# A change to a kernel

A Trainium2 kernel in Tile. Each change is traced through the code before it is run; then its result is given, and at the end why.

## The inputs

From the reference program:

~~~python
D_MODEL = 2048
BATCH = 1
SEQ = 256
DEPTH = 1
GLA_HEADS = 4
GLA_DK = 256
GLA_DV = 512
GLA_GATE_RANK = 16
GLA_TAU = 16.0
GLA_CHUNK = 64
GLA_QK = GLA_HEADS * GLA_DK
GLA_VW = GLA_HEADS * GLA_DV
DIL_PATTERNS = ((128, 1), (512, 4), (2048, 16))
DIL_GROUPS = len(DIL_PATTERNS)
DIL_HEADS = 8
DIL_HEAD_DIM = 128
DIL_BLOCK = 128
DIL_W = DIL_GROUPS * DIL_HEADS * DIL_HEAD_DIM
DIL_OUT = DIL_HEADS * DIL_HEAD_DIM
ROPE_THETA = 10000.0
IN_SPLITS = (GLA_QK, GLA_QK, GLA_VW, GLA_VW, GLA_GATE_RANK, DIL_W, DIL_W, DIL_W, D_MODEL, D_MODEL)
IN_WIDTH = 2 * GLA_QK + 2 * GLA_VW + GLA_GATE_RANK + 3 * DIL_W + 2 * D_MODEL
VALUE_SEGMENTS = (2, 7)
D_FF = 5632
N_MOD = 9
LN_EPS = 1e-5
DN_ALPHA = (2.0 * DEPTH) ** 0.25
DN_BETA = (8.0 * DEPTH) ** -0.25
kernel_name = "hybrid_gla_dilated_macaron_deepnorm_adaln"
_drawn_inputs = setup_inputs
def setup_inputs(seed: int = 0) -> dict:
    key = jax.random.key(seed)
    ks = jax.random.split(key, 24)
    f32 = jnp.float32
    nrm = lambda k, shape, s: jax.random.normal(k, shape, f32) * s
    col_scale = jnp.concatenate([jnp.full((w,), DN_BETA if i in VALUE_SEGMENTS else 1.0, f32)
                                 for i, w in enumerate(IN_SPLITS)])
    return {
        "x": nrm(ks[0], (BATCH, SEQ, D_MODEL), 1.0),
        "c": nrm(ks[1], (BATCH, D_MODEL), 1.0),
        "positions": jnp.broadcast_to(jnp.arange(SEQ, dtype=jnp.int32), (BATCH, SEQ)),
        "w_ada": nrm(ks[2], (DEPTH, D_MODEL, N_MOD * D_MODEL), D_MODEL ** -0.5),
        "b_ada": nrm(ks[3], (DEPTH, N_MOD * D_MODEL), 0.02),
        "ln1_g": 1.0 + nrm(ks[4], (DEPTH, D_MODEL), 0.02),
        "ln1_b": nrm(ks[5], (DEPTH, D_MODEL), 0.02),
        "w_ffn1_gu": nrm(ks[6], (DEPTH, D_MODEL, 2 * D_FF), D_MODEL ** -0.5),
        "w_ffn1_down": nrm(ks[7], (DEPTH, D_FF, D_MODEL), DN_BETA * D_FF ** -0.5),
        "w_in": nrm(ks[8], (DEPTH, D_MODEL, IN_WIDTH), D_MODEL ** -0.5) * col_scale,
        "w_alpha2": nrm(ks[9], (DEPTH, GLA_GATE_RANK, GLA_QK), GLA_GATE_RANK ** -0.5),
        "b_alpha": nrm(ks[10], (DEPTH, GLA_QK), 0.1),
        "gla_norm_g": 1.0 + nrm(ks[11], (DEPTH, GLA_HEADS, GLA_DV), 0.02),
        "w_branch_a": nrm(ks[12], (DEPTH, GLA_VW, D_MODEL), GLA_VW ** -0.5),
        "w_branch_b": nrm(ks[13], (DEPTH, DIL_OUT, D_MODEL), DIL_OUT ** -0.5),
        "w_out": nrm(ks[14], (DEPTH, D_MODEL, D_MODEL), DN_BETA * D_MODEL ** -0.5),
        "ln2_g": 1.0 + nrm(ks[15], (DEPTH, D_MODEL), 0.02),
        "ln2_b": nrm(ks[16], (DEPTH, D_MODEL), 0.02),
        "w_ffn2_gu": nrm(ks[17], (DEPTH, D_MODEL, 2 * D_FF), D_MODEL ** -0.5),
        "w_ffn2_down": nrm(ks[18], (DEPTH, D_FF, D_MODEL), DN_BETA * D_FF ** -0.5),
        "ln3_g": 1.0 + nrm(ks[19], (DEPTH, D_MODEL), 0.02),
        "ln3_b": nrm(ks[20], (DEPTH, D_MODEL), 0.02),
    }
def setup_inputs(seed=0):
    import zlib
    import numpy as np
    out = dict(_drawn_inputs(seed))
    spreads = {}
    factors = {'b_ada': 3.454,
     'ln1_g': 2.757,
     'b_alpha': 5.171,
     'gla_norm_g': 27.678,
     'ln2_g': 2.719,
     'ln2_b': 2.883,
     'ln3_g': 8.53,
     'ln3_b': 8.379,
     'ln1_b': 3.301}
    for name, (base, spread) in spreads.items():
        noise = np.random.default_rng([zlib.crc32(name.encode()), seed]).standard_normal(out[name].shape)
        drawn = base * np.exp(spread * noise) if base else spread * noise
        out[name] = __import__('jax').numpy.asarray(drawn.astype(out[name].dtype))
    for name, factor in factors.items():
        out[name] = (out[name] * factor).astype(out[name].dtype)
    return out
~~~

## The kernel

This version passes the check below.

~~~python
import math
from contextlib import ExitStack
import numpy as np
import concourse.bass as bass
import concourse.tile as tile
from concourse import mybir
from concourse._compat import with_exitstack
F32 = mybir.dt.float32
F32R = mybir.dt.float32r
I32 = mybir.dt.int32
AF = mybir.ActivationFunctionType
ALU = mybir.AluOpType
P = 128
D = 2048
S = 256
NT = 2
KD = D // P
DFF = 5632
NC5 = 512
G = 4
H = 2
EPS = 1e-5
ALPHA = 2.0 ** 0.25
HD = 128
MASKED = -1.0e30
OFF_GQ, OFF_GK, OFF_GV, OFF_GR, OFF_LR = 0, 1024, 2048, 4096, 6144
OFF_DQ, OFF_DK, OFF_DV = 6160, 6160 + 3072, 6160 + 6144
OFF_GA = 6160 + 9216
OFF_GB = OFF_GA + 2048
C_TRI, C_M, C_RST, C_FRQ = 0, 128, 128 + 768, 128 + 768 + 256
C_END = C_FRQ + 64
def constants():
    ident = np.eye(P, dtype=np.float32)
    c = np.zeros((P, C_END), np.float32)
    i = np.arange(P)
    c[:, C_TRI:C_TRI + P] = i[:, None] <= i[None, :]
    q, k = (i + P)[:, None], np.arange(2 * P)[None, :]
    for g, (w, r) in enumerate(((128, 1), (512, 4), (2048, 16))):
        ok = (k <= q) & (q - k <= w) & ((q - k) % r == 0)
        c[:, C_M + g * 2 * P:C_M + (g + 1) * 2 * P] = np.where(ok, 0.0, MASKED)
    c[:, C_RST:C_RST + S] = (np.arange(S) % 64 != 0)[None, :]
    c[:, C_FRQ:C_FRQ + 64] = (10000.0 ** (-np.arange(64) / 64)).astype(np.float32)[None, :]
    return ident, c
SA = 3
RAW = 3
class Flow:
    def __init__(self):
        self.tasks = []
        self.idle = []
    def spawn(self, gen):
        t = [gen, 0]
        self.tasks.append(t)
        self._one(t)
    def _one(self, t):
        try:
            t[1] = (next(t[0]) or 1) - 1
        except StopIteration:
            self.tasks.remove(t)
    def step(self):
        for t in list(self.tasks):
            if t in self.tasks:
                if t[1]:
                    t[1] -= 1
                else:
                    self._one(t)
    def until(self, cond):
        n = 0
        while not cond():
            self.step()
            for f in self.idle:
                f()
            n += 1
            assert n < 5000, "side work never ready"
class Count:
    def __init__(self, n):
        self.n = n
    def take(self, k=1):
        while self.n < k:
            yield
        self.n -= k
    def give(self, k=1):
        self.n += k
class Lhs:
    def __init__(self, flow):
        self.flow, self.tiles, self.ready = flow, {}, set()
    def get(self, k, t):
        key = (k // 4, t)
        if key not in self.ready:
            self.flow.until(lambda: key in self.ready)
        b = self.tiles[k // 4]
        return b[:, 0, k % 4, t * P:(t + 1) * P], b[:, 1, k % 4, t * P:(t + 1) * P]
class Item:
    def __init__(self, w, r0, c0):
        self.w, self.r0, self.c0, self.raw, self.wh = w, r0, c0, None, {}
class Unit:
    def __init__(self, item, j, ts, chunk, first, last):
        self.item, self.j, self.ts, self.chunk, self.first, self.last = item, j, ts, chunk, first, last
        self.ve = 0
@with_exitstack
def layer(ctx, tc, a):
    nc = tc.nc
    pool = lambda n, b, **k: ctx.enter_context(tc.tile_pool(name=n, bufs=b, **k))
    cst = pool("cst", 1)
    st = pool("stream", 3)
    bp = pool("blocks", 13)
    sp = pool("small", 8)
    tp = pool("tiny", 2)
    pa = pool("pacc", 4, space=bass.MemoryType.PSUM)
    pm = pool("pmisc", 4, space=bass.MemoryType.PSUM)
    dr = pool("dram", 1, space=bass.MemoryType.DRAM)
    ctx.enter_context(tc.manual_schedule())
    V, A_, T = nc.vector, nc.scalar, nc.tensor
    fl = Flow()
    n_sml, n_mps, n_acc = Count(8), Count(4), Count(4)
    def blk(shape, dt=F32, name="blk"):
        return bp.tile(shape, dt, tag="blk", name=name)
    def sml(shape=(P, NC5), dt=F32, name="sml"):
        yield from n_sml.take()
        return sp.tile(list(shape), dt, tag="sml", name=name)
    def mps(shape=(P, NC5)):
        yield from n_mps.take()
        return pm.tile(list(shape), F32, tag="mps", name="mps")
    items, units = [], []
    class Chunk:
        def __init__(self, w, r0, c0, nk, lhs, done, k0=0, head=False, tail=False):
            self.lhs, self.done, self.k0, self.ps = lhs, done, k0, None
            its = [Item(w, r0 + g * G * P, c0) for g in range(nk // G)]
            items.extend(its)
            seq = []
            both = tuple(range(NT))
            n = len(its)
            gs = list(range(n))
            if head:
                seq += [(g, j, (t,)) for t in both for g in gs[:2] for j in range(2)]
                gs = gs[2:]
            mid = gs[:-2] if tail else gs
            seq += [(g, j, both) for g in mid for j in range(2)]
            if tail:
                seq += [(g, j, (t,)) for t in both for g in gs[-2:] for j in range(2)]
            for g, j, ts in seq:
                u = Unit(its[g], j, ts, self, g == 0 and j == 0, g == n - 1 and j == 1)
                u.k = k0 + g * G + j * H
                units.append(u)
    def load(it):
        it.raw = st.tile([P, G, NC5], F32, tag="raw", name="raw", bufs=RAW)
        nc.sync.dma_start(it.raw, it.w[it.r0:it.r0 + G * P, it.c0:it.c0 + NC5].rearrange("(k p) n -> p k n", p=P))
    def split(u):
        it, j = u.item, u.j
        if j in it.wh:
            return
        r = it.raw[:, j * H:(j + 1) * H]
        wh = st.tile([P, H, NC5], F32R, tag="wh", name="wh", bufs=SA + 1)
        A_.copy(wh, r)
        wl = st.tile([P, H, NC5], F32R, tag="wl", name="wl", bufs=SA + 1)
        (nc.gpsimd if u.ve else V).tensor_sub(wl, r, wh.bitcast(F32))
        it.wh[j] = wh, wl
        if len(it.wh) == G // H:
            next_load()
    def mm3(ps, xh, xl, wh, wl, first, last):
        T.matmul(ps, lhsT=xh, rhs=wh, start=first, stop=False)
        T.matmul(ps, lhsT=xh, rhs=wl, start=False, stop=False)
        T.matmul(ps, lhsT=xl, rhs=wh, start=False, stop=last)
    def emit(u):
        c, it = u.chunk, u.item
        if c.ps is None:
            fl.until(lambda: n_acc.n >= NT)
            n_acc.n -= NT
            c.ps = [pa.tile([P, NC5], F32, tag="acc", name="acc") for _ in range(NT)]
        wh, wl = it.wh[u.j]
        lhs = {(i, t): c.lhs.get(u.k + i, t) for t in u.ts for i in range(H)}
        for t in u.ts:
            for i in range(H):
                xh, xl = lhs[i, t]
                mm3(c.ps[t], xh, xl, wh[:, i], wl[:, i], u.first and i == 0, u.last and i == H - 1)
        if u.last:
            for t in u.ts:
                fl.spawn(c.done(t, c.ps[t]))
    w_ada, b_ada = a["w_ada"][0], a["b_ada"][0]
    rw = lambda v: v.rearrange("(t p) -> t p", p=P)
    rows2 = sp.tile([88, P], F32, tag="sml", name="rows2")
    ident = cst.tile([P, P], F32, name="ident")
    rowc = sp.tile([KD, P], F32, tag="sml", name="rowc")
    nc.sync.dma_start(rowc, rw(a["c"][0]))
    nc.sync.dma_start(ident, a["ident"])
    A_.dma_start(rows2[0:16], rw(b_ada[P * P:]))
    A_.dma_start(rows2[16:32], rw(a["ln1_g"][0]))
    A_.dma_start(rows2[32:48], rw(a["ln1_b"][0]))
    A_.dma_start(rows2[48:64], rw(a["ln2_g"][0]))
    A_.dma_start(rows2[64:80], rw(a["ln2_b"][0]))
    A_.dma_start(rows2[80:88], rw(a["b_alpha"][0]))
    rows1 = sp.tile([P, P], F32, tag="sml", name="rows1")
    A_.dma_start(rows1, rw(b_ada[0:P * P]))
    ones = cst.tile([P, 1], F32, name="ones")
    V.memset(ones, 1.0)
    onesm = cst.tile([P, P], F32, name="onesm")
    V.memset(onesm, 1.0)
    eps = cst.tile([P, 1], F32, name="eps")
    V.memset(eps, EPS)
    pcol = pm.tile([P, NC5], F32, tag="mps", name="pcol")
    T.transpose(pcol[:, 0:KD], rowc, ident[0:KD, 0:KD])
    cact = cst.tile([P, KD], F32, name="cact")
    A_.activation(cact, pcol[:, 0:KD], AF.Silu)
    pcol2 = pm.tile([P, NC5], F32, tag="mps", name="pcol2")
    T.transpose(pcol2[:, 0:88], rows2, ident[0:88, 0:88])
    cols2 = cst.tile([P, 88], F32, name="cols2")
    A_.copy(cols2, pcol2[:, 0:88])
    pcol1 = pm.tile([P, NC5], F32, tag="mps", name="pcol1")
    T.transpose(pcol1[:, 0:P], rows1, ident)
    cols1 = cst.tile([P, P], F32, name="cols1")
    A_.copy(cols1, pcol1[:, 0:P])
    bcol = lambda m: cols1[:, m * 16:(m + 1) * 16] if m < 8 else cols2[:, 0:16]
    lng = {1: (cols2[:, 16:32], cols2[:, 32:48]), 2: (cols2[:, 48:64], cols2[:, 64:80])}
    balpha = cols2[:, 80:88]
    modc = {m: cst.tile([P, KD], F32, name=f"mod{m}") for m in (0, 1, 3, 4, 6, 7)}
    gates, have = {}, set()
    PLUS1 = (1, 4, 7)
    pieces = [(m, q) for q in range(4) for m in (1, 0)] + [(m, q) for m in (2, 4, 3, 7, 6, 5, 8) for q in range(4)]
    BIG = 8
    ada_loads = [(i, g0, 4) for i in range(BIG) for g0 in range(0, KD, 4)]
    ada_loads += [(i, g0, 2) for i in range(BIG, len(pieces)) for g0 in range(0, KD, 2)]
    started = []
    ada = dict(load=0, n=0, held=0, tiles={})
    def ada_load():
        if ada["load"] == len(ada_loads):
            return
        if ada["load"] == 8 and not started:
            ada["held"] += 1
            return
        i, g0, n = ada_loads[ada["load"]]
        m, q = pieces[i]
        if n == 4:
            t = blk([P, 4, NC5], name="abig")
        else:
            t = st.tile([P, 2, NC5], F32, tag="araw", name="araw", bufs=3)
        c0 = m * D + q * NC5
        nc.sync.dma_start(t, w_ada[g0 * P:(g0 + n) * P, c0:c0 + NC5].rearrange("(k p) n -> p k n", p=P))
        ada["tiles"][i, g0] = t
        ada["load"] += 1
    def ada_reduce(m, q, parts, wait):
        if wait:
            yield wait
        ps = yield from mps()
        if m in modc:
            for j in range(4):
                for i, pt in enumerate(parts):
                    T.matmul(ps[:, j:j + 1], lhsT=pt[:, j * P:(j + 1) * P], rhs=ones,
                             start=i == 0, stop=i == len(parts) - 1)
            n_sml.give(len(parts) - 1)
            yield
            b = bcol(m)[:, 4 * q:4 * q + 4]
            o = modc[m][:, 4 * q:4 * q + 4]
            if m in PLUS1:
                V.scalar_tensor_tensor(o, ps[:, 0:4], 1.0, b, op0=ALU.add, op1=ALU.add)
            else:
                V.tensor_add(o, ps[:, 0:4], b)
        else:
            T.matmul(ps, lhsT=onesm, rhs=parts[0], start=True, stop=True)
            yield
            if m not in gates:
                gates[m] = blk([P, D], name="gate")
            A_.activation(gates[m][:, q * NC5:(q + 1) * NC5], ps, AF.Copy, scale=1.0 if m == 5 else 0.5)
        n_mps.give()
        have.add((m, q))
    def ada_run():
        def prep(i):
            if i >= len(pieces):
                return None
            m, q = pieces[i]
            part = sp.tile([P, NC5], F32, tag="part", name="part", bufs=2)
            if m not in modc:
                V.memset(part, 0.0)
                nc.gpsimd.dma_start(part[0:1], b_ada[None, m * D + q * NC5:m * D + (q + 1) * NC5])
            return part
        part = prep(0)
        for i, (m, q) in enumerate(pieces):
            parts = [part]
            if i < BIG:
                part2 = yield from sml(name="part2")
                parts.append(part2)
            for k in range(KD):
                if k == 8:
                    nxt = prep(i + 1)
                n = 4 if i < BIG else 2
                w = ada["tiles"][i, k - k % n][:, k % n]
                pt = parts[k % len(parts)]
                if k < len(parts) and m in modc:
                    V.tensor_scalar(pt, w, cact[:, k:k + 1], None, op0=ALU.mult)
                else:
                    V.scalar_tensor_tensor(pt, w, cact[:, k:k + 1], pt, op0=ALU.mult, op1=ALU.add)
                if k % n == n - 1:
                    ada_load()
                ada["n"] += 1
                if k == KD - 1:
                    fl.spawn(ada_reduce(m, q, parts, 2 if started else 0))
                    part = nxt
                yield
    def put_split(lhs, kg, t, src, ve=None):
        if kg not in lhs.tiles:
            lhs.tiles[kg] = blk([P, 2, 4, S], F32R, name="lhs")
        b = lhs.tiles[kg]
        hs = b[:, 0, :, t * P:(t + 1) * P]
        A_.copy(hs, src)
        (ve or V).tensor_sub(b[:, 1, :, t * P:(t + 1) * P], src, hs.bitcast(F32))
        lhs.ready.add((kg, t))
    def transpose4(ps, src, c0):
        for j in range(4):
            T.transpose(ps[:, j], src[:, c0 + j * P:c0 + (j + 1) * P], ident)
    def modulate(ps, xm, scale, shift, k0, act):
        for j in range(4):
            k = k0 + j
            if act:
                A_.activation(xm[:, j], ps[:, j], AF.Identity, bias=shift[:, k:k + 1], scale=scale[:, k:k + 1])
            else:
                V.tensor_scalar(xm[:, j], ps[:, j], scale[:, k:k + 1], shift[:, k:k + 1], op0=ALU.mult, op1=ALU.add)
    def brow_load(v, name):
        t = blk([P, D], name=name)
        nc.gpsimd.dma_start(t, v[None, :].to_broadcast([P, D]))
        return t
    class Norm:
        def __init__(self):
            self.sts = [tp.tile([P, 4, 6], F32, tag=f"bst{t}", name="bst", bufs=1) for t in range(NT)]
            self.n = [0, 0]
        def piece(self, t, n):
            V.bn_stats(self.sts[t][:, n], xs[t][:, n * NC5:(n + 1) * NC5])
            self.n[t] += 1
        def finish(self, t):
            mv = tp.tile([P, 2], F32, tag="mv", name="mv")
            V.bn_aggr(mv, self.sts[t].rearrange("p a b -> p (a b)"))
            rs = tp.tile([P, 1], F32, tag="rs", name="rs")
            A_.activation(rs, mv[:, 1:2], AF.Sqrt, bias=eps)
            V.reciprocal(rs, rs)
            nm = tp.tile([P, 1], F32, tag="nm", name="nm")
            V.scalar_tensor_tensor(nm, mv[:, 0:1], -1.0, rs, op0=ALU.mult, op1=ALU.mult)
            for q in range(4):
                sl = slice(q * NC5, (q + 1) * NC5)
                if q % 2:
                    A_.activation(xs[t][:, sl], xs[t][:, sl], AF.Identity, bias=nm, scale=rs)
                else:
                    V.tensor_scalar(xs[t][:, sl], xs[t][:, sl], mv[:, 0:1], rs, op0=ALU.subtract, op1=ALU.mult)
    xs = [None, None]
    def ln_to(i, X, scm, shm, after):
        gc, bc = lng[i]
        gs = cst.tile([P, KD], F32, name=f"gs{i}")
        bs = cst.tile([P, KD], F32, name=f"bs{i}")
        left = [NT]
        def gen(norm, t):
            if t == 0:
                while not all((m, q) in have for m in (scm, shm) for q in range(4)):
                    yield
                V.tensor_mul(gs, gc, modc[scm])
                V.tensor_mul(bs, bc, modc[scm])
                V.tensor_add(bs, bs, modc[shm])
            norm.finish(t)
            if t == 0:
                yield 4
            for q in range(4):
                ps = yield from mps([P, 4, P])
                transpose4(ps, xs[t], q * NC5)
                xm = yield from sml([P, 4, P], name="xm")
                modulate(ps, xm, gs, bs, 4 * q, (q + t) % 2)
                n_mps.give()
                put_split(X, q, t, xm)
                n_sml.give()
            left[0] -= 1
            if not left[0]:
                yield 2
                yield from after()
        return gen
    def affine(i, t, gb, bb, then=None):
        for q in range(4):
            sl = slice(q * NC5, (q + 1) * NC5)
            V.tensor_mul(xs[t][:, sl], xs[t][:, sl], gb[:, sl])
            V.tensor_add(xs[t][:, sl], xs[t][:, sl], bb[:, sl])
            if then:
                then(t, sl)
            yield
    def tok_to_lhs(src, lhs, kg, t, wait=1):
        yield wait
        ps = yield from mps([P, 4, P])
        transpose4(ps, src, 0)
        yield
        put_split(lhs, kg, t, ps)
        n_mps.give()
    def ffn(w_gu, w_dn, X, gm, ln, norm, pieced):
        f = [None, None]
        folded = set()
        downs = {0: 0, 1: 0, 2: 0}
        partial = {}
        def gate_sink(c, sg):
            def done(t, ps):
                s = yield from sml(name="sg")
                sg[t] = s
                A_.activation(s, ps, AF.Silu)
                n_acc.give()
            return done
        def up_tail(t, sg, hT, kg):
            s = sg[t]
            yield from tok_to_lhs(s, hT, kg, t)
            n_sml.give()
        def up_sink(c, sg, hT, kg):
            def done(t, ps):
                V.tensor_mul(sg[t], sg[t], ps)
                n_acc.give()
                yield from up_tail(t, sg, hT, kg)
            return done
        def pieced_sink(c, e, q, sg, hT, kg):
            def done(t, ps):
                if q == 0 and (c, e, t) == (c, 0, 0):
                    partial[c] = blk([P, 2, NT, NC5], name="part8")
                p = partial[c][:, e, t]
                if q == 0:
                    A_.copy(p, ps)
                    n_acc.give()
                    return
                if q < 3:
                    V.tensor_add(p, p, ps)
                    n_acc.give()
                    return
                if e == 0:
                    s = yield from sml(name="sg")
                    sg[t] = s
                    V.tensor_add(s, p, ps)
                    n_acc.give()
                    A_.activation(s, s, AF.Silu)
                else:
                    V.tensor_add(p, p, ps)
                    n_acc.give()
                    V.tensor_mul(sg[t], sg[t], p)
                    yield from up_tail(t, sg, hT, kg)
            return done
        def fold():
            while not all((gm, q) in have for q in range(4)):
                yield
            for n in range(4):
                sl = slice(n * NC5, (n + 1) * NC5)
                for t in range(NT):
                    V.tensor_mul(f[t][:, sl], f[t][:, sl], gates[gm][:, sl])
                    yield
                    V.scalar_tensor_tensor(xs[t][:, sl], xs[t][:, sl], ALPHA, f[t][:, sl], op0=ALU.mult, op1=ALU.add)
                    folded.add((t, n))
                    yield
        def down_sink(pi, n):
            sl = slice(n * NC5, (n + 1) * NC5)
            def done(t, ps):
                if pi == 0:
                    if f[t] is None:
                        f[t] = blk([P, D], name="f")
                    A_.copy(f[t][:, sl], ps)
                    n_acc.give()
                elif pi == 1:
                    V.tensor_add(f[t][:, sl], f[t][:, sl], ps)
                    n_acc.give()
                    downs[1] += 1
                    if downs[1] == 8:
                        yield 2
                        yield from fold()
                else:
                    while (t, n) not in folded:
                        yield
                    tmp = yield from sml(name="res")
                    V.tensor_mul(tmp, ps, gates[gm][:, sl])
                    n_acc.give()
                    V.tensor_add(xs[t][:, sl], xs[t][:, sl], tmp)
                    n_sml.give()
                    norm.piece(t, n)
                    if n == 3:
                        yield from ln(norm, t)
            return done
        for pi, part in enumerate(((0, 1, 2, 3), (4, 5, 6, 7), (8, 9, 10))):
            hT = Lhs(fl)
            if pi == 0 and pieced:
                sgs = {c: [None, None] for c in part}
                for q in range(4):
                    for c in part:
                        for e in range(2):
                            Chunk(w_gu, q * NC5, e * DFF + c * NC5, 4, X,
                                  pieced_sink(c, e, q, sgs[c], hT, c), k0=4 * q)
            else:
                for c in part:
                    sg = [None, None]
                    kg = c - part[0]
                    Chunk(w_gu, 0, c * NC5, KD, X, gate_sink(c, sg), head=pi == 0 and c == 0)
                    Chunk(w_gu, 0, DFF + c * NC5, KD, X, up_sink(c, sg, hT, kg))
            for n in range(4):
                Chunk(w_dn, part[0] * NC5, n * NC5, 4 * len(part), hT, down_sink(pi, n), tail=pi == 2 and n == 3)
    x_in = a["x"][0]
    xs[:] = [blk([P, D], name=f"x{t}") for t in range(NT)]
    X1 = Lhs(fl)
    def x_loads(q):
        for t in range(NT):
            nc.sync.dma_start(xs[t][:, q * NC5:(q + 1) * NC5], x_in[t * P:(t + 1) * P, q * NC5:(q + 1) * NC5])
    def x1_groups():
        for q in range(4):
            while not ((0, q) in have and (1, q) in have):
                yield
            for t in range(NT):
                ps = yield from mps([P, 4, P])
                transpose4(ps, xs[t], q * NC5)
                xm = yield from sml([P, 4, P], name="xm")
                modulate(ps, xm, modc[1], modc[0], 4 * q, t)
                n_mps.give()
                put_split(X1, q, t, xm)
                n_sml.give()
    X2, X3 = Lhs(fl), Lhs(fl)
    spill = [dr.tile([P, D], F32, name=f"spill{t}") for t in range(NT)]
    def after1():
        gb = brow_load(a["ln1_g"][0], "lng")
        bb = brow_load(a["ln1_b"][0], "lnb")
        yield 3
        for t in range(NT):
            yield from affine(1, t, gb, bb)
            nc.gpsimd.dma_start(spill[t], xs[t])
    norm1 = Norm()
    ffn(a["w_ffn1_gu"][0], a["w_ffn1_down"][0], X1, 2, ln_to(1, X2, 4, 3, after1), norm1, True)
    for u in units[2:64:3]:
        u.ve = 1
    n1 = len(units)
    w_in = a["w_in"][0]
    consts = cst.tile([P, C_END], F32, name="consts")
    def win(c0, done, **k):
        Chunk(w_in, 0, c0, KD, X2, done, **k)
    cosf = cst.tile([P, NT, 64], F32, name="cosf")
    sinf = cst.tile([P, NT, 2, 64], F32, name="sinf")
    def rope_tables():
        posi = cst.tile([P, NT], I32, name="posi")
        nc.gpsimd.dma_start(posi, a["positions"][0].rearrange("(t p) -> p t", p=P))
        yield 3
        posf = cst.tile([P, NT], F32, name="posf")
        V.tensor_copy(posf, posi)
        TWO_PI = 2 * math.pi
        c1 = 6.28125
        c2 = math.floor((TWO_PI - c1) * 2.0 ** 17) / 2.0 ** 17
        c3 = math.floor((TWO_PI - c1 - c2) * 2.0 ** 26) / 2.0 ** 26
        c4 = TWO_PI - c1 - c2 - c3
        MAGIC = 1.5 * 2.0 ** 23
        PIL = 3.1415925
        for t in range(NT):
            akk = yield from sml([P, 2, 64], name="akk")
            ang, kk = akk[:, 0], akk[:, 1]
            V.tensor_scalar(ang, consts[:, C_FRQ:C_FRQ + 64], posf[:, t:t + 1], None, op0=ALU.mult)
            V.tensor_scalar(kk, ang, 1.0 / TWO_PI, MAGIC, op0=ALU.mult, op1=ALU.add)
            V.tensor_scalar(kk, kk, MAGIC, None, op0=ALU.subtract)
            for cc in (c1, c2, c3, c4):
                V.scalar_tensor_tensor(ang, kk, -cc, ang, op0=ALU.mult, op1=ALU.add)
            V.tensor_scalar(ang, ang, -PIL, PIL, op0=ALU.max, op1=ALU.min)
            yield
            A_.activation(sinf[:, t, 1], ang, AF.Sin)
            yield
            V.tensor_scalar(sinf[:, t, 0], sinf[:, t, 1], -1.0, None, op0=ALU.mult)
            V.tensor_scalar(kk, ang, math.pi / 2, -TWO_PI, op0=ALU.is_gt, op1=ALU.mult)
            V.scalar_tensor_tensor(ang, ang, math.pi / 2, kk, op0=ALU.add, op1=ALU.add)
            V.tensor_scalar(ang, ang, -PIL, PIL, op0=ALU.max, op1=ALU.min)
            yield
            A_.activation(cosf[:, t], ang, AF.Sin)
            n_sml.give()
            yield
    dec = {}
    def decays():
        nc.gpsimd.dma_start(consts, a["consts"])
        wlr = yield from sml([P, KD, 16], name="wlr")
        nc.gpsimd.dma_start(wlr, w_in[:, OFF_LR:OFF_LR + 16].rearrange("(k p) n -> p k n", p=P))
        wal = blk([16, 1024], F32, name="wal")
        nc.gpsimd.dma_start(wal, a["w_alpha2"][0])
        yield 3
        wlrh = yield from sml([P, KD, 16], F32R, name="wlrh")
        wlrl = yield from sml([P, KD, 16], F32R, name="wlrl")
        A_.copy(wlrh, wlr)
        V.tensor_sub(wlrl, wlr, wlrh.bitcast(F32))
        lrT = yield from sml([16, S], name="lrT")
        while len(X2.ready) < 8:
            yield
        for t in range(NT):
            ps = yield from mps()
            for k in range(KD):
                xh, xl = X2.get(k, t)
                mm3(ps[:, 0:16], xh, xl, wlrh[:, k], wlrl[:, k], k == 0, k == KD - 1)
            yield
            lr = tp.tile([P, 16], F32, tag="lr", name="lr", bufs=2)
            V.tensor_copy(lr, ps[:, 0:16])
            n_mps.give()
            yield
            ps2 = yield from mps()
            T.transpose(ps2[0:16, 0:P], lr, ident)
            yield
            V.tensor_copy(lrT[:, t * P:(t + 1) * P], ps2[0:16, 0:P])
            n_mps.give()
        n_sml.give(3)
        eb = blk([P, 8, S], name="eb")
        einv = blk([P, 8, S], name="einv")
        eend = blk([P, 8, S], name="eend")
        dec.update(eb=eb, einv=einv, eend=eend)
        yield
        for f2 in range(4):
            ps = yield from mps([P, 2, S])
            for j in range(2):
                f = 2 * f2 + j
                T.matmul(ps[:, j], lhsT=wal[:, f * P:(f + 1) * P], rhs=lrT, start=True, stop=True)
            yield
            for j in range(2):
                f = 2 * f2 + j
                A_.activation(eend[:, f], ps[:, j], AF.Abs, bias=balpha[:, f:f + 1])
                V.tensor_scalar(einv[:, f], ps[:, j], balpha[:, f:f + 1], 0.0, op0=ALU.add, op1=ALU.min)
            n_mps.give()
        n_sml.give()
        h4 = [slice(0, 4), slice(4, 8)]
        for h in h4:
            A_.activation(eend[:, h], eend[:, h], AF.Exp, scale=-1.0)
            yield
        for h in h4:
            A_.activation(eend[:, h], eend[:, h], AF.Ln, bias=1.0)
            yield
        eb4 = eb.rearrange("p f (c s) -> p (f c) s", s=64)
        ee4 = eend.rearrange("p f (c s) -> p (f c) s", s=64)
        for h in h4:
            V.tensor_sub(einv[:, h], einv[:, h], eend[:, h])
            yield
        for f in range(8):
            V.tensor_tensor_scan(eb[:, f], consts[:, C_RST:C_RST + S], einv[:, f], 0.0, op0=ALU.mult, op1=ALU.add)
            yield
        for h in h4:
            hh = slice(h.start * 4, h.stop * 4)
            V.tensor_sub(ee4[:, hh], eb4[:, hh, 63:64].to_broadcast([P, 16, 64]), eb4[:, hh])
            yield
            A_.activation(einv[:, h], eb[:, h], AF.Exp, scale=-1.0 / 16)
            yield
            A_.activation(eend[:, h], eend[:, h], AF.Exp, scale=1.0 / 16)
            yield
            A_.activation(eb[:, h], eb[:, h], AF.Exp, scale=1.0 / 16)
            yield
            dec[h.start // 4] = True
    tri = consts[:, C_TRI:C_TRI + P].bitcast(I32)
    oaT = Lhs(fl)
    gla = [dict() for _ in range(2)]
    def tok_T(src, t, ps_of, dst):
        s = yield from sml(name="tt")
        A_.copy(s, src)
        n_acc.give()
        yield
        ps = yield from mps([P, 4, P])
        transpose4(ps, s, 0)
        n_sml.give()
        yield
        dst(t, ps)
        n_mps.give()
    def q_sink(pr):
        def done(t, src):
            g = gla[pr]
            if t == 0:
                qk = blk([P, 2, 4, S], name="gqk")
                g["qd"], g["a23"] = qk[:, 0], qk[:, 1]
                g["kk"] = blk([P, 4, 4, 2, 64], name="gkk")
            def put(t, ps):
                V.scalar_tensor_tensor(g["qd"][:, :, t * P:(t + 1) * P], ps, 1.0 / 16,
                                       dec["eb"][:, 4 * pr:4 * pr + 4, t * P:(t + 1) * P], op0=ALU.mult, op1=ALU.mult)
                g["q", t] = True
            while pr not in dec:
                yield
            yield from tok_T(src, t, None, put)
        return done
    def k_sink(pr):
        def done(t, src):
            g = gla[pr]
            while pr not in dec:
                yield
            eb, einv, eend = dec["eb"], dec["einv"], dec["eend"]
            kk, a23 = g["kk"], g["a23"]
            f0 = 4 * pr
            def put(t, ps):
                for i in range(4):
                    f = f0 + i
                    pc = ps[:, i].rearrange("p (c s) -> p c s", s=64)
                    cs = slice(2 * t, 2 * t + 2)
                    sl = slice(t * P, (t + 1) * P)
                    V.tensor_mul(kk[:, i, cs, 0], pc, einv[:, f, sl].rearrange("p (c s) -> p c s", s=64))
                    V.tensor_mul(kk[:, i, cs, 1], pc, eend[:, f, sl].rearrange("p (c s) -> p c s", s=64))
            yield from tok_T(src, t, None, put)
            g["k", t] = True
            if t == 0:
                yield
                for i in range(4):
                    f = f0 + i
                    V.tensor_scalar(a23[:, i, 0:64], kk[:, i, 0, 1], eb[:, f, 127:128], None, op0=ALU.mult)
                    A_.copy(a23[:, i, 64:128], kk[:, i, 1, 1])
                    V.tensor_scalar(a23[:, i, 128:256], a23[:, i, 0:128], eb[:, f, 191:192], None, op0=ALU.mult)
                    if i % 2:
                        yield
                g["a"] = True
        return done
    def v_sink(h):
        g = gla[h // 2]
        def done(t, src):
            v = yield from sml(name="gv")
            A_.copy(v, src)
            g["v", h % 2, t] = v
            n_acc.give()
        return done
    def head_task(h):
        pr, hh = divmod(h, 2)
        g = gla[pr]
        gn = yield from sml(name="gn")
        nc.gpsimd.dma_start(gn, a["gla_norm_g"][0, h][None, :].to_broadcast([P, NC5]))
        at = yield from sml([P, 3, P], name="at")
        V.memset(at, 0.0)
        while not all(x in g for x in (("q", 0), ("q", 1), ("k", 0), ("k", 1), "a", ("v", hh, 0), ("v", hh, 1))):
            yield
        yield
        kf = g["kk"].rearrange("p i c e s -> p i (c e s)")
        qd, a23 = g["qd"], g["a23"]
        vs = [g["v", hh, t] for t in range(NT)]
        ps = yield from mps()
        k2 = (2 * hh, 2 * hh + 1)
        jobs = (
            (0, 64, lambda i: kf[:, i, 0:64], 0),
            (64, 128, lambda i: kf[:, i, 64:192], 1),
            (128, 128, lambda i: a23[:, i, 0:128], 2),
            (192, 128, lambda i: a23[:, i, 128:256], 3),
            (256, 64, lambda i: kf[:, i, 256:320], 2),
            (320, 128, lambda i: kf[:, i, 320:448], 3),
        )
        for c0, np_, key, ci in jobs:
            for i in k2:
                T.matmul(ps[0:np_, c0:c0 + 64], lhsT=key(i), rhs=qd[:, i, ci * 64:(ci + 1) * 64],
                         start=i == k2[0], stop=i == k2[1])
        yield
        for b, c0 in ((0, 0), (2, 256)):
            V.copy_predicated(at[0:64, b, 0:64], tri[0:64, 0:64], ps[0:64, c0:c0 + 64])
            V.copy_predicated(at[:, b, 64:128], tri[:, 64:128], ps[:, c0 + 64:c0 + 128])
        V.tensor_copy(at[:, 1], ps[:, 128:256])
        n_mps.give()
        yield
        ops = []
        for t in range(NT):
            o = yield from mps()
            ops.append(o)
            if t == 0:
                T.matmul(o, lhsT=at[:, 0], rhs=vs[0], start=True, stop=True)
            else:
                T.matmul(o, lhsT=at[:, 1], rhs=vs[0], start=True, stop=False)
                T.matmul(o, lhsT=at[:, 2], rhs=vs[1], start=False, stop=True)
            yield
        n_sml.give(3)
        for t in range(NT):
            o = yield from sml(name="go")
            ssq = tp.tile([P, 1], F32, tag="ssq", name="ssq")
            A_.activation(o, ops[t], AF.Square, accum_out=ssq)
            A_.activation(ssq, ssq, AF.Sqrt, bias=eps, scale=1.0 / 512)
            V.reciprocal(ssq, ssq)
            V.scalar_tensor_tensor(o, ops[t], ssq, gn, op0=ALU.mult, op1=ALU.mult)
            n_mps.give()
            g["o", hh, t] = o
            yield
        n_sml.give()
    def gr_sink(h):
        pr, hh = divmod(h, 2)
        g = gla[pr]
        def done(t, ps):
            s = yield from sml(name="gr")
            A_.activation(s, ps, AF.Silu)
            n_acc.give()
            while ("o", hh, t) not in g:
                yield
            o = g["o", hh, t]
            V.tensor_mul(o, o, s)
            n_sml.give()
            yield from tok_to_lhs(o, oaT, h, t)
            n_sml.give()
        return done
    def starter(gen, units_from):
        u = units[units_from]
        u.start = getattr(u, "start", []) + [gen]
    for pr in range(2):
        b = len(units)
        h = 2 * pr
        if pr == 0:
            win(OFF_GV + h * NC5, v_sink(h), head=True)
            win(OFF_GQ + pr * NC5, q_sink(pr))
            win(OFF_GK + pr * NC5, k_sink(pr))
        else:
            win(OFF_GQ + pr * NC5, q_sink(pr))
            win(OFF_GK + pr * NC5, k_sink(pr))
            win(OFF_GV + h * NC5, v_sink(h))
        m = len(units)
        win(OFF_GR + h * NC5, gr_sink(h))
        win(OFF_GV + (h + 1) * NC5, v_sink(h + 1))
        m2 = len(units)
        win(OFF_GR + (h + 1) * NC5, gr_sink(h + 1))
        if pr == 0:
            starter(lambda: decays(), n1)
            starter(lambda: rope_tables(), n1 + 24)
        starter(lambda h=h: head_task(h), m)
        starter(lambda h=h: head_task(h + 1), m2)
    mgd = [dr.tile([P, D], F32, name=f"mgd{t}") for t in range(NT)]
    def branch_a():
        for n in range(4):
            sg = [None, None]
            def ga(t, ps, sg=sg):
                s = yield from sml(name="sga")
                A_.activation(s, ps, AF.Sigmoid)
                n_acc.give()
                sg[t] = s
            def ya(t, ps, sg=sg, n=n):
                V.tensor_mul(sg[t], sg[t], ps)
                n_acc.give()
                nc.gpsimd.dma_start(mgd[t][:, n * NC5:(n + 1) * NC5], sg[t])
                yield
                n_sml.give()
            win(OFF_GA + n * NC5, ga)
            Chunk(a["w_branch_a"][0], 0, n * NC5, KD, oaT, ya)
    SC = HD ** -0.5
    obT = Lhs(fl)
    sgb = []
    def gate_b():
        def gb(n):
            def done(t, ps):
                if not sgb:
                    sgb.extend(blk([P, D], name="sgb") for _ in range(NT))
                A_.activation(sgb[t][:, n * NC5:(n + 1) * NC5], ps, AF.Sigmoid)
                n_acc.give()
                return
                yield
            return done
        for n in range(4):
            win(OFF_GB + n * NC5, gb(n))
    def att_set(hs4):
        d = dict(qk={}, v={}, n=0, ob=[None, None], left=[4, 4])
        def qk_sink(which, g):
            def done(t, ps):
                if which == 0 and t == 0:
                    d["qk"][g] = blk([P, 2, 4, S], name="qkT")
                dst = d["qk"][g][:, which]
                p4 = ps.rearrange("p (h e d) -> p h e d", h=4, e=2)
                r1 = yield from sml([P, 4, 2, 64], name="r1")
                r2 = yield from sml([P, 4, 2, 64], name="r2")
                cb = cosf[:, t][:, None, None, :].to_broadcast([P, 4, 2, 64])
                V.tensor_mul(r1, p4, cb)
                for e in range(2):
                    sb = sinf[:, t, e][:, None, :].to_broadcast([P, 4, 64])
                    V.tensor_mul(r2[:, :, e], p4[:, :, 1 - e], sb)
                n_acc.give()
                V.tensor_add(r1, r1, r2)
                n_sml.give()
                yield 2
                pt = yield from mps([P, 4, P])
                transpose4(pt, r1.rearrange("p h e d -> p (h e d)"), 0)
                n_sml.give()
                yield
                A_.copy(dst[:, :, t * P:(t + 1) * P], pt)
                n_mps.give()
                d["n"] += 1
            return done
        def v_sink(g):
            def done(t, ps):
                if g != 1 and t == 0:
                    d["v2", g // 2] = blk([P, 2, NT, NC5], name="dv")
                d["v"][g] = d["v2", g // 2][:, g % 2]
                A_.copy(d["v"][g][:, t], ps)
                n_acc.give()
                d["n"] += 1
                return
                yield
            return done
        def job(j, t):
            qk = d["qk"]
            nk = P * (t + 1)
            sS = bp.tile([P, 3, 256], F32, tag="sS", name="sS", bufs=2)
            for g in range(3):
                ps = yield from mps()
                T.matmul(ps[:, 0:nk], lhsT=qk[g][:, 0, j, t * P:(t + 1) * P], rhs=qk[g][:, 1, j, 0:nk],
                         start=True, stop=True)
                m0 = C_M + g * 2 * P + (1 - t) * P
                V.tensor_add(sS[:, g, 0:nk], ps[:, 0:nk], consts[:, m0:m0 + nk])
                n_mps.give()
            mx = tp.tile([P, 1], F32, tag="mx", name="mx")
            V.tensor_reduce(mx, sS[:, :, 0:nk], axis=mybir.AxisListType.XY, op=ALU.max)
            V.tensor_scalar(mx, mx, -SC, None, op0=ALU.mult)
            den = tp.tile([P, 1], F32, tag="den", name="den")
            yield
            A_.activation(sS[:, :, 0:nk], sS[:, :, 0:nk], AF.Exp, bias=mx, scale=SC, accum_out=den)
            V.reciprocal(den, den)
            yield
            pTs = []
            for kb in range(t + 1):
                pt = yield from mps([P, 4, P])
                for g in range(3):
                    T.transpose(pt[:, g], sS[:, g, kb * P:(kb + 1) * P], ident)
                pT = yield from sml([P, 3, P], name="pT")
                A_.copy(pT, pt[:, 0:3])
                n_mps.give()
                pTs.append(pT)
            yield
            ops = yield from mps()
            n_mm = 3 * (t + 1)
            i = 0
            for kb in range(t + 1):
                for g in range(3):
                    T.matmul(ops[:, 0:HD], lhsT=pTs[kb][:, g], rhs=d["v"][g][:, kb, j * HD:(j + 1) * HD],
                             start=i == 0, stop=i == n_mm - 1)
                    i += 1
            n_sml.give(t + 1)
            yield
            if d["ob"][t] is None:
                d["ob"][t] = yield from sml(name="ob")
            V.tensor_scalar(d["ob"][t][:, j * HD:(j + 1) * HD], ops[:, 0:HD], den, None, op0=ALU.mult)
            n_mps.give()
            d["left"][t] -= 1
        def lane(t):
            while d["n"] < 18:
                yield
            yield 1 + t
            for j in range(4):
                yield from job(j, t)
            while max(d["left"]):
                yield
            yield from tok_to_lhs(d["ob"][t], obT, hs4, t)
            n_sml.give()
        for which, off in ((0, OFF_DQ), (1, OFF_DK)):
            for g in range(3):
                win(off + g * 1024 + hs4 * NC5, qk_sink(which, g))
        for g in range(3):
            win(OFF_DV + g * 1024 + hs4 * NC5, v_sink(g))
        n = len(units)
        if hs4 == 0:
            branch_a()
        else:
            gate_b()
        for t in range(NT):
            starter(lambda t=t: lane(t), n)
    att_set(0)
    att_set(1)
    mT = Lhs(fl)
    def mg_sink(n):
        sl = slice(n * NC5, (n + 1) * NC5)
        def done(t, ps):
            mg = yield from sml(name="mg")
            nc.gpsimd.dma_start(mg, mgd[t][:, sl])
            V.tensor_mul(sgb[t][:, sl], sgb[t][:, sl], ps)
            n_acc.give()
            yield 2
            V.tensor_add(mg, mg, sgb[t][:, sl])
            yield from tok_to_lhs(mg, mT, n, t)
            n_sml.give()
        return done
    for n in range(4):
        Chunk(a["w_branch_b"][0], 0, n * NC5, 8, obT, mg_sink(n))
    def reload():
        xs[:] = [blk([P, D], name=f"x{t}b") for t in range(NT)]
        for t in range(NT):
            nc.gpsimd.dma_start(xs[t], spill[t])
        return
        yield
    norm2 = Norm()
    def after2():
        gb = brow_load(a["ln2_g"][0], "lng")
        bb = brow_load(a["ln2_b"][0], "lnb")
        yield 3
        for t in range(NT):
            yield from affine(2, t, gb, bb)
    ln2 = ln_to(2, X3, 7, 6, after2)
    def out_sink(n):
        sl = slice(n * NC5, (n + 1) * NC5)
        def done(t, ps):
            while (5, n) not in have:
                yield
            tmp = yield from sml(name="res")
            V.tensor_mul(tmp, ps, gates[5][:, sl])
            n_acc.give()
            V.scalar_tensor_tensor(xs[t][:, sl], xs[t][:, sl], ALPHA, tmp, op0=ALU.mult, op1=ALU.add)
            n_sml.give()
            norm2.piece(t, n)
            if n == 3:
                yield from ln2(norm2, t)
        return done
    m = n2 = len(units)
    for n in range(4):
        Chunk(a["w_out"][0], 0, n * NC5, KD, mT, out_sink(n), tail=n == 3)
    starter(lambda: reload(), m)
    n3 = len(units)
    norm3 = Norm()
    lnrows = []
    def rows3():
        lnrows.extend((brow_load(a["ln3_g"][0], "lng3"), brow_load(a["ln3_b"][0], "lnb3")))
        return
        yield
    def ln3(norm, t):
        norm.finish(t)
        yield from affine(3, t, *lnrows, then=lambda t, sl: nc.sync.dma_start(a["out"][0][t * P:(t + 1) * P, sl], xs[t][:, sl]))
    ffn(a["w_ffn2_gu"][0], a["w_ffn2_down"][0], X3, 8, ln3, norm3, False)
    starter(lambda: rows3(), len(units) - 24)
    arun = ada_run()
    pace = [(-1, 32), (11, 64), (27, 96), (43, 128), (n1 - 10, 320), (n2, 512), (len(units) - 110, 576), (len(units) + 1, 576)]
    def due(p):
        for (p0, d0), (p1, d1) in zip(pace, pace[1:]):
            if p < p1:
                return d0 + (d1 - d0) * (p - p0) / (p1 - p0)
    def ada_step():
        next(arun, None)
    fl.idle.append(ada_step)
    for _ in range(3):
        ada_load()
    x_loads(0)
    fl.spawn(x1_groups())
    while ada["n"] < 32:
        ada_step()
    nload = [0]
    def next_load():
        if nload[0] < len(items):
            load(items[nload[0]])
            nload[0] += 1
    for _ in range(RAW):
        next_load()
    started.append(1)
    for _ in range(ada["held"]):
        ada_load()
    while not ((0, 0) in X1.ready and (0, 1) in X1.ready):
        fl.step()
    ns = 0
    for p, u in enumerate(units):
        while ns < min(len(units), p + 1 + SA):
            split(units[ns])
            ns += 1
        if p in (6, 18, 34):
            x_loads(1 + p // 16)
        for gen in getattr(u, "start", ()):
            fl.spawn(gen())
        emit(u)
        fl.step()
        while ada["n"] < due(p):
            ada_step()
    fl.until(lambda: not fl.tasks)
_INS = ['x', 'c', 'positions', 'w_ada', 'b_ada', 'ln1_g', 'ln1_b', 'w_ffn1_gu', 'w_ffn1_down', 'w_in',
        'w_alpha2', 'b_alpha', 'gla_norm_g', 'w_branch_a', 'w_branch_b', 'w_out', 'ln2_g', 'ln2_b',
        'w_ffn2_gu', 'w_ffn2_down', 'ln3_g', 'ln3_b']
def kernel(**inputs):
    import concourse.bacc as _bacc
    from concourse.bass_utils import run_bass_kernel_spmd as _run
    nc = _bacc.Bacc("TRN2", target_bir_lowering=False, num_devices=1)
    ident, consts = constants()
    arrays, aps = {}, {}
    every = [(n, np.ascontiguousarray(inputs[n])) for n in _INS] + [("ident", ident), ("consts", consts)]
    for name, v in every:
        arrays[f"in_{name}"] = v
        aps[name] = nc.dram_tensor(f"in_{name}", v.shape, mybir.dt.from_np(v.dtype), kind="ExternalInput").ap()
    aps["out"] = nc.dram_tensor("out_0", (1, S, D), F32, kind="ExternalOutput").ap()
    with tile.TileContext(nc) as tc:
        layer(tc, aps)
    r = _run(nc, [arrays], core_ids=[0])
    return r.results[0]["out_0"]
~~~

## The check

Each version is built for the chip and then run in the instruction-level simulator with its race detector on. The run must end, and the outputs must be finite and agree with the reference within bounds. A version can fail by a data race, a semaphore race, a deadlock, NaN or inf, wrong values, a read of memory that it has not written, or a refusal by the build. The simulator fills memory that was never written with NaN and refuses most reads of bytes that still belong to an earlier tile. Tile gives a tile its slot at its first write; tiles of one tag take their slots in the order in which the code first writes them, while other ready work may be reordered; a deadlock over slots is found when the kernel is built.

## Change 1, to the kernel above

~~~diff
--- before.py
+++ after.py
@@ -491,13 +491,16 @@
             nc.sync.dma_start(xs[t][:, q * NC5:(q + 1) * NC5], x_in[t * P:(t + 1) * P, q * NC5:(q + 1) * NC5])
     def x1_groups():
         for q in range(4):
-            while not ((0, q) in have and (1, q) in have):
-                yield
+            pss = []
             for t in range(NT):
                 ps = yield from mps([P, 4, P])
                 transpose4(ps, xs[t], q * NC5)
+                pss.append(ps)
+            while not ((0, q) in have and (1, q) in have):
+                yield
+            for t in range(NT):
                 xm = yield from sml([P, 4, P], name="xm")
-                modulate(ps, xm, modc[1], modc[0], 4 * q, t)
+                modulate(pss[t], xm, modc[1], modc[0], 4 * q, t)
                 n_mps.give()
                 put_split(X1, q, t, xm)
                 n_sml.give()
@@ -1011,9 +1014,11 @@
     started.append(1)
     for _ in range(ada["held"]):
         ada_load()
+    for ns in range(2):
+        split(units[ns])
     while not ((0, 0) in X1.ready and (0, 1) in X1.ready):
         fl.step()
-    ns = 0
+    ns = 2
     for p, u in enumerate(units):
         while ns < min(len(units), p + 1 + SA):
             split(units[ns])
~~~

### Trace

1. The diff, hunk by hunk.
 - `x1_groups`: for each `q`, both `mps` tiles are taken and both `transpose4(ps, xs[t], q * NC5)` are issued ahead of the `have` wait. Two PSUM slots of tag `mps` are held across it. `modulate` reads `pss[t]`.
 - Before the ready loop: `split(units[0])` and `split(units[1])` are moved up. They touch `raw`, `wh`, `wl` and one `next_load`.
 - `ns = 0` becomes `ns = 2`.

2. PSUM count: can the held pair starve `ada_reduce`? `n_mps` starts at 4. `fl.spawn(x1_groups())` runs to its first yield, takes two and leaves 2. The loop `while ada["n"] < 32` handles pieces (1,0) and (0,0). `started` is empty, so their wait is 0; each `ada_reduce` takes one tile, issues its matmuls and yields. The count is 0 and nobody is blocked. In the first `fl.step()` both reduces do their vector op, `n_mps.give()` and `have.add`. The x1 task resumes at the next step. Four slots hold four live tiles; `pcol`, `pcol2` and `pcol1` were read earlier by their Scalar copies. This closes without a deadlock.

3. First trip, q = 0: who writes `xs[t][:, 0:512]`? `x_loads(0)` is called just before the spawn, and it issues both `nc.sync.dma_start(xs[t][:, q * NC5:...], ...)`. The transposes come later in code order, so Tile gives them a dependency on the DMAs. `ident` is loaded near the top. This trip is sound.

4. Moved splits: is `raw` present, and is `ns` right? Three `next_load()` calls run before `started.append(1)`, so items 0 to 2 are loaded. Piece 0 of ffn1 uses `Chunk(..., 4, X, ...)`, giving one item with j = 0 and j = 1, so units 0 and 1 are both item 0. The second split makes `len(it.wh) == 2` and calls `next_load()` for item 3, which reuses item 0's `raw` slot after its readers. `wh` and `wl` have SA + 1 = 4 slots, of which two are used. At p = 0 the loop splits units 2 and 3, reaching p + 1 + SA = 4. `units[2:64:3]` leaves units 0 and 1 on Vector. `ns = 2` names the next unsplit unit. This hunk closes.

5. Second trip, q = 1: who has written `xs[t][:, 512:1024]` when it is transposed? In the ready loop, the resumed task does for t = 0 and t = 1 an `sml`, `modulate`, `n_mps.give()`, `put_split`, `n_sml.give()`. Counts: `n_sml` went 8 to 6 for the two `part2` tiles, and each reduce gives one back, so no `sml` blocks. `n_mps` is back at 4. After t = 1 the for loop moves to q = 1 with no yield: `ps = yield from mps(...)` succeeds at once and `transpose4(ps, xs[0], 512)` is issued, then the same for `xs[1]`.

6. The only writers of those columns before then would be `x_loads(1)`, called under `if p in (6, 18, 34)` as `x_loads(1 + p // 16)`, that is, at p = 6. The unit loop has not begun at the time of step 5. Formerly the trip waited on `(0, 1) in have and (1, 1) in have`; pace `(11, 64)` puts ada step 64 near p = 11, after p = 6. That wait also kept the transpose behind the load, and it now stands after the transpose.

7. Could Tile still place the DMA first? Dependencies follow the order traced: the transpose reads, the later DMA writes, which makes a write-after-read edge. The DMA therefore waits for the transposes. `xs[0]` and `xs[1]` have slots from `x_loads(0)`, but only columns 0 to 511 were written. Earlier tiles of tag `blk` are three `abig` loads plus those issued through `ada_load` afterwards, while the pool has 13 slots; nothing earlier has been freed before the two x tiles claim theirs. The bytes were never written and hold NaN.

8. Later trips: q = 2 is reached once (.,1) is in `have`, near p = 11, while `x_loads(2)` is at p = 18. q = 3 follows near p = 27, before p = 34. Both repeat the fault.

9. Consequence: the TensorE transposes read unwritten columns, the result would pass `modulate` and `put_split` into `X1` groups 1 to 3, and from there into all ffn1 gate and up sums.

10. Weighing: slot counts, the moved splits and `ns` hold. The fault of steps 5 to 7 is certain on every schedule, and first met at the q = 1 transposes of `xs[0]`. It should be reported as a read of memory never written; NaN in the results is the same fault seen later.

Verdict before the run: it reads memory that it has not written, or goes out of bounds (chance of passing: 3 in 100).

### Result

The version produced NaN or inf.

~~~text
NonfiniteError: mps_258 has 16384 nan elements, 100%
~~~

## Trying a fix

Steps 5 to 8 found it. The message's `mps_258` carries the name of the transposed tiles, and 16384 is 128 × 128, one `T.transpose` of unloaded `xs[t]` columns. Each trip must wait for its own `x_loads(q)`; waiting inside `x1_groups` keeps the early transposes and covers steps 8's trips.

~~~diff
--- before.py
+++ after.py
@@ -487,9 +487,13 @@
     xs[:] = [blk([P, D], name=f"x{t}") for t in range(NT)]
     X1 = Lhs(fl)
+    loaded = set()
     def x_loads(q):
+        loaded.add(q)
         for t in range(NT):
             nc.sync.dma_start(xs[t][:, q * NC5:(q + 1) * NC5], x_in[t * P:(t + 1) * P, q * NC5:(q + 1) * NC5])
     def x1_groups():
         for q in range(4):
+            while q not in loaded:
+                yield
             pss = []
             for t in range(NT):
~~~

Each transpose now follows its load in traced order, so Tile adds the wait. `x_loads(1)`, `x_loads(2)` and `x_loads(3)` come at p = 6, 18 and 34, before units 16, 32 and 48 need their groups. No PSUM tile is held during the new wait; afterwards two of four are held, leaving two for `ada_reduce`. The remaining risk is the slot order under the new wait, which looks small. Chance of passing: 90 in 100.

The patched version passed the check.

The pass confirms that the missing load order was the fault. The patch cures it without excess order: each trip waits only for its own `x_loads(q)`, and the transposes still precede the `have` wait. It gives up the q = 1 transposes in the ready loop. The patched version was not run on a chip; the moved splits were not tested alone.

## Why change 1 failed

The rule, from the code and the check, is that a read traced before its writer gets the old bytes; Tile can only hold the later DMA behind that read. Before the change only the `have` wait, which `pace` ends after p = 6, 18 and 34, put the later trips' transposes behind their `x_loads` in the trace; in that order Tile could make each transpose wait for its DMA. A chip would be harmed: the transposes would take whatever SBUF held into `X1` (not run).

The trace in hindsight. Steps 5 to 7 decided it, and step 8 rightly extends it to the later trips.
Step 5 is false in "`n_sml` went 8 to 6 for the two `part2` tiles": each reduce gives one back on its spawn, before the next `part2` is taken, so the count runs 8, 7, 8, 7, 8. Its conclusion that no `sml` blocks stands.
Step 2 is loose in "their Scalar copies": `pcol` is read by the Silu `A_.activation` into `cact`, and only `pcol2` and `pcol1` by `A_.copy`. Its count stands.
Step 7 is false in counting the loads "issued through `ada_load` afterwards" among the earlier `blk` tiles: only the three `abig` loads are traced before `x_loads(0)` first writes the x tiles. Its conclusion that those bytes were never written stands.
Step 10 is false in "It should be reported as a read of memory never written", and the verdict's class with it: the message is a NonfiniteError on a PSUM tile.
The patched version keeps the moved splits, `ns = 2` and the held pair of `mps` tiles, and it passes with them. No second fault showed.

To carry over. When a change lifts a read above a wait in a generator, check whether that wait also kept the read behind a load issued later in the trace, and run the second trip by hand, since a loop without a yield starts it at once.
